# A change to a kernel

A Trainium2 kernel in raw Bass. Each change is traced through the code before it is run; then its result is given, and at the end why.

## The inputs

From the reference program:

~~~python
D_MODEL = 1024
BATCH = 1
SEQ = 128
DEPTH = 1
DEC_BATCH = 1
DEC_SEQ = 512
PAST_LEN = 128
GRID_W = 64
N_HEADS = 8
KV_HEADS = 2
HEAD_DIM = 128
Q_GROUP = N_HEADS // KV_HEADS
ATTN_WIDTH = N_HEADS * HEAD_DIM
KV_WIDTH = KV_HEADS * HEAD_DIM
WINDOW = 128
BLOCK = 128
ROPE_BASE = 10000.0
ROPE_AXIS_FREQS = HEAD_DIM // 4
LRU_WIDTH = 1024
LRU_BLOCKS = 8
LRU_BLOCK_W = LRU_WIDTH // LRU_BLOCKS
LRU_C = 8.0
CONV_W = 4
CONV_PAD_LEFT = 2
PEER_HEADS = 8
N_KEYS = 128
N_EXPERTS = N_KEYS * N_KEYS
PK_DIM = 256
PK_HALF = PK_DIM // 2
PEER_TOPK = 16
PEER_CHUNK = 128
NORM_EPS = 1e-6
NEG_INF = -1e30
IN_COLS = ATTN_WIDTH + 2 * KV_WIDTH + 2 * LRU_WIDTH + 2 * D_MODEL
IN_SPLITS = (ATTN_WIDTH,
             ATTN_WIDTH + KV_WIDTH,
             ATTN_WIDTH + 2 * KV_WIDTH,
             ATTN_WIDTH + 2 * KV_WIDTH + LRU_WIDTH,
             ATTN_WIDTH + 2 * KV_WIDTH + 2 * LRU_WIDTH,
             ATTN_WIDTH + 2 * KV_WIDTH + 2 * LRU_WIDTH + D_MODEL)
~~~

The reference program's inputs, by name, type and shape:

~~~text
x_prompt: float32 [1, 128, 1024]
x_sample: float32 [1, 512, 1024]
c: float32 [1, 1024]
cache_k: float32 [1, 1, 128, 2, 128]
cache_v: float32 [1, 1, 128, 2, 128]
state_h_fwd: float32 [1, 1, 1024]
state_h_bwd: float32 [1, 1, 1024]
c_ctx: float32 [1024]
norm_attn_g: float32 [1, 1024]
norm_ffn_g: float32 [1, 1024]
final_g: float32 [1024]
w_ada: float32 [1, 1024, 6144]
b_ada: float32 [1, 6144]
w_in: float32 [1, 1024, 5632]
attn_sink: float32 [1, 8]
conv_w: float32 [1, 4, 1024]
conv_b: float32 [1, 1024]
lru_w_a: float32 [1, 2, 8, 128, 128]
lru_b_a: float32 [1, 2, 1024]
lru_w_i: float32 [1, 2, 8, 128, 128]
lru_b_i: float32 [1, 2, 1024]
lru_lambda: float32 [1, 2, 1024]
w_attn_o: float32 [1, 1024, 1024]
w_rnn_o: float32 [1, 1024, 1024]
w_out: float32 [1, 1024, 1024]
peer_w_q: float32 [1, 1024, 2048]
peer_keys: float32 [1, 8, 2, 128, 128]
peer_u: float32 [1, 16384, 1024]
peer_v: float32 [1, 16384, 1024]
~~~

## The kernel

This version passes the check below. Parts that the changes do not touch are left out, as marked.

~~~python
from contextlib import ExitStack
import concourse.bass as bass
from concourse import mybir
ALU = mybir.AluOpType
ACT = mybir.ActivationFunctionType
AX_X = mybir.AxisListType.X
F32 = mybir.dt.float32
U32 = mybir.dt.uint32
P = 128
GELU_C = 0.044715
GELU_S = 0.7978845608028654
NEG_BIG = -3.0e38
class Chain:
# ... lines 14 to 19 left out
    def wait(self, n=None):
        self.eng.wait_ge(self.sem, self.n if n is None else n)
# ... lines 22 to 24 left out
def hybrid_step(nc, ins, outs, ada_scratch):
    y_prompt, y_sample, new_k, new_v, new_hf, new_hb = outs
    D = ins["w_in"].shape[1]
    KD = D // P
    HD = ins["cache_k"].shape[-1]
    NKV = ins["cache_k"].shape[-2]
    NH = ins["attn_sink"].shape[-1]
    G = NH // NKV
    KVW = NKV * HD
    LB = ins["lru_w_a"].shape[2]
    HP = ins["peer_keys"].shape[1] * 2
    PH = HP // 2
    NKEY = ins["peer_keys"].shape[3]
    TOPK = 16
    SLOTS = PH * TOPK
    EPS = 1e-6
    SCALE = float(HD) ** -0.5
    TC = 256
# ... lines 43 to 48 left out
    TOK = [ins["x_prompt"].shape[1], ins["x_sample"].shape[1]]
    NT = [n // P for n in TOK]
    CH0 = [0, NT[0]]
    NCH = sum(NT)
    PHASES = (0, 1)
    CTX = TOK[1]
    bank, use, order = {}, {}, []
    bank_uses = [0] * 8
    def unit(key, b):
        bank[key] = b
        bank_uses[b] += 1
        use[key] = bank_uses[b]
        order.append(key)
# ... lines 62 to 72 left out
    assert len(ada_lru) == LB
    for i, n in enumerate(ada_first):
        unit(("ada", n), i % 4)
    unit(("mod",), 4)
    def norm1_units(ph):
        for t in range(NT[ph]):
            for i in range(2):
                unit((ph, "xt", t, i), 2 * (t % 2) + i)
    for ph in PHASES:
        if ph == 0:
            norm1_units(0)
        def gates(j):
            for g in range(4):
                unit((ph, "gate", j, g), 4 + g)
        def output_units(a, o):
            for m in range(KD):
                unit((ph, o, m), 4 + m % 4)
                if m + AHEAD < KD:
                    unit((ph, a, m + AHEAD), m % AHEAD)
        for j in range(LB):
            unit((ph, "xr", j), 2 * (j % 2))
# ... lines 94 to 100 stand in the diff
                gates(j - 1)
# ... lines 102 to 107 stand in the diff
            unit((ph, "kt"), 1)
        for h in range(NH):
            unit((ph, "q", h), 4 + h % G)
        qs = quads(ph)
        for h in range(G):
            unit((ph, "s", qs[0], h), h)
        for i, q in enumerate(qs):
            if i + 1 < len(qs):
                for h in range(G):
                    unit((ph, "s", qs[i + 1], h), h)
            unit((ph, "o", q), 6)
            if i == len(qs) - 1:
                unit((ph, "ga", 0), 0)
            for h in range(G):
                unit((ph, "pt", q, h), 4 + h % 2)
            if i:
                unit((ph, "ot", qs[i - 1]), 7)
        unit((ph, "ga", 1), 1)
        unit((ph, "ot", qs[-1]), 7)
        for m in range(2, AHEAD):
            unit((ph, "ga", m), m)
# ... lines 129 to 137 left out
        h2_units(NT[ph] - 1)
        if ph == 0:
            norm1_units(1)
        ada_after = {3 * i + 3: n for i, n in enumerate(ada_topk)}
        for hp in range(HP):
            unit((ph, "pq", hp), 4 + hp % 2)
            if hp:
                unit((ph, "sc", hp - 1), (hp - 1) % 2)
                if ph == 0 and hp in ada_after:
                    unit(("ada", ada_after[hp]), 2)
        unit((ph, "sc", HP - 1), (HP - 1) % 2)
        if ph == 0:
            unit(("state",), 7)
    WR = 4
    tiles, last_unit = [], {}
    def tile(key, unit_key):
        tiles.append(key)
        last_unit[key] = unit_key
    tile(("keys",), ("keys", HP // 4 - 1))
    for n in ada_first:
        tile(("ada", n), ("ada", n))
    for ph in PHASES:
# ... lines 160 to 165 stand in the diff
                    tile((ph, a, m + AHEAD), (ph, a, m + AHEAD + 1))
        for j in range(0, LB, 2):
            tile((ph, "xr", j), (ph, "xr", j + 1))
            tile((ph, "xg", j), (ph, "xg", j + 1))
            if ph == 0:
                for n in ada_lru[j:j + 2]:
# ... lines 172 to 178 stand in the diff
            tile((ph, "v"), (ph, "kv"))
        for h in range(0, NH, 2):
            tile((ph, "q", h), (ph, "q", h + 1))
        output_tiles("ga", "ao")
        for n in range(D // TC):
            tile((ph, "out", n), (ph, "mix", n, NT[ph] - 1))
        for i in range(0, HP, 2):
            tile((ph, "pq", i), (ph, "pq", i + 1))
# ... lines 187 to 194 stand in the diff
        if key[0] == "ada":
            w, c = ins["w_ada"][0], key[1] * TC
        else:
            ph, what, i = (*key, 0)[:3]
            w_in = ins["w_in"][0]
            w, c = {
                "xr": (w_in, C_XR + i * P), "xg": (w_in, C_XG + i * P),
                "gr": (w_in, C_GR + i * P), "ga": (w_in, C_GA + i * P),
                "k": (w_in, C_K), "v": (w_in, C_V), "q": (w_in, C_Q + i * P),
                "ro": (ins["w_rnn_o"][0], i * P), "ao": (ins["w_attn_o"][0], i * P),
                "out": (ins["w_out"][0], i * TC), "pq": (ins["peer_w_q"][0], i * P),
            }[what]
        return w.rearrange("(k p) n -> p k n", p=P)[:, :, c:c + TC]
    RING = 18
    C1 = CH0[1]
    steps = [[("u", C1)]] + [[("u", c + 1), ("v", c)] for c in range(C1, NCH - 1)] + [[("v", NCH - 1)]]
    DIAGS = 4
    SOFT_LAG = 22
    FRONT_V = SLOTS // 2
    PIECES = PH + 4
    EARLY_SLOTS, EARLY = 6, 36
    EARLY_ROWS = 2
    late_v = SLOTS - FRONT_V
    first_turns = [("u", C1, k) for k in range(EARLY)]
    for i in range(SLOTS - EARLY):
        first_turns.append(("u", C1, EARLY + i))
        n0, n1 = (j * late_v // (SLOTS - EARLY) for j in (i, i + 1))
        first_turns += [("v", 0, FRONT_V + k) for k in range(n0, n1)]
    step_turns = [first_turns] + [[(*step[n % len(step)], n // len(step)) for n in range(len(step) * SLOTS)]
                                  for step in steps[1:]]
    turns = [turn for part in step_turns for turn in part]
    diffs_at, begin = {}, 0
    for step, part in zip(steps, step_turns):
        done = EARLY_ROWS * (2 * PH - 2) if begin == 0 else 0
        if step[0][0] == "u" and step[0][1] + 1 < NCH:
# ... lines 230 to 254 stand in the diff
        by.append("tensor" if table == "v" and (c < NCH - 1 or k % 2 == 0) else "vector")
        taken[by[-1]] += 1
        count_after.append(taken[by[-1]])
    slot_of = [n % EARLY_SLOTS for n in range(EARLY)]
    slot_of += [(EARLY_SLOTS + n) % RING for n in range(len(turns) - EARLY)]
    held_before, fills, landings = [], [0] * RING, []
    holder = [None] * RING
    for n, r in enumerate(slot_of):
        held_before.append(holder[r])
        holder[r] = n
        fills[r] += 1
        landings.append(16 * fills[r])
# ... lines 267 to 273 stand in the diff
            return ctx.enter_context(nc.sbuf_tensor(name, shape, dt))
        def sem(name):
            return ctx.enter_context(nc.semaphore(name))
        N1 = TOK[1]
        TILE = KD * TC
        big = sb("big", [P, WR * TILE + 2 * KD * N1])
        w_tile = [big[:, s * TILE:(s + 1) * TILE].rearrange("p (k n) -> p k n", k=KD) for s in range(WR)]
        keys_tile = big[:, slot[("keys",)] * TILE:(slot[("keys",)] + 1) * TILE].rearrange("p (i d) -> p i d", i=HP)
        o_h = WR * TILE
        hT = big[:, o_h:o_h + KD * N1].rearrange("p (k n) -> p k n", k=KD)
        featT = big[:, o_h + KD * N1:o_h + 2 * KD * N1].rearrange("p (k n) -> p k n", k=KD)
        mix_region = sb("mix_region", [P, KD * N1])
        mixT = mix_region[:, :].rearrange("p (k n) -> p k n", k=KD)
        lru_w = mix_region[:, :].rearrange("p (w n e) -> p w n e", w=4, n=LB)
        top_v = mix_region[:, 0:4 * HP * TOPK].rearrange("p (t h k) -> p t h k", t=4, h=HP)
        top_i = mix_region[:, 4 * HP * TOPK:8 * HP * TOPK].bitcast(U32).rearrange("p (t h k) -> p t h k", t=4, h=HP)
        acc = [mix_region[:, (2 + i) * D:(3 + i) * D] for i in range(2)]
        assert 8 * HP * TOPK <= 2 * D
# ... lines 292 to 320 left out
        v_sb = attn[:, at_v:at_cos].rearrange("p (t n) -> p t n", n=KVW)
# ... lines 322 to 331 left out
        gf_row = sb("gf_row", [P, 2, D])
        final_row = sb("final_row", [P, D])
# ... lines 334 to 336 left out
        sp = sb("sp", [P, 8, 2 * LB])
        half_b = sb("half_b", [P, 4 * LB])
        nq = NKV * (NT[0] + NT[1])
        q_max, q_neg, q_dif, q_sum, q_es, q_tot, q_inv = (
            sb(n, [P, nq, G]) for n in ("q_max", "q_neg", "q_dif", "q_sum", "q_es", "q_tot", "q_inv"))
        nrm = sb("nrm", [P, 3 * NCH, 8])
        state = sb("state", [P, 2 * LB])
        state_out = sb("state_out", [2 * LB, P])
        eidx = sb("eidx", [P, NCH, SLOTS], U32)
        gw = sb("gw", [P, NCH, SLOTS])
        iota16 = sb("iota16", [P, TOPK])
        best = sb("best", [P, 3, SLOTS])
        pos = sb("pos", [P, 3, SLOTS], U32)
        sel = sb("sel", [P, 4, SLOTS])
        it_f = sb("it_f", [P, HP, TOPK])
        sred = sb("sred", [P, 2, PH])
        dots = sb("dots", [P, SLOTS])
# ... lines 354 to 359 stand in the diff
        ring += [big[:, i * D:(i + 1) * D] for i in range(WR * TILE // D)]
        ring += [big[:, o_h + KD * N1 + i * D:o_h + KD * N1 + (i + 1) * D] for i in range(KD * N1 // D)]
        assert len(ring) == RING
        late2 = mix_region[:, 2 * D:4 * D].rearrange("p (h n) -> p h n", h=HP)
        late34 = big[:, o_h:o_h + KD * N1].rearrange("p (t h n) -> p t h n", t=2, h=HP)
        psum = [ctx.enter_context(nc.psum_tensor(f"bank{b}", [P, 512], F32)) for b in range(8)]
        def ps(key):
            return psum[bank[key]]
        bank_full = [sem(f"bank_full{b}") for b in range(8)]
        bank_free = [sem(f"bank_free{b}") for b in range(8)]
        tile_full = [sem(f"tile_full{s}") for s in range(WR)]
# ... lines 371 to 392 left out
        row0_in = [sem(f"row0_in{r}") for r in range(RING0)]
        slot0_used, sums0_done = sem("slot0_used"), sem("sums0_done")
# ... lines 395 to 410 left out
        def values_done(eng, Q, h):
            if h >= 2:
                eng.wait_ge(o_part, (G - 1) * Q + h - 1)
            elif Q:
                eng.wait_ge(bank_full[bank[o_units[Q - 1]]], use[o_units[Q - 1]])
        @block.sync
        def _(sp_):
# ... lines 418 to 422 left out
                (V_BA, ins["lru_b_a"].rearrange("o d (r x) -> (o d r) x", x=P)),
                (V_BI, ins["lru_b_i"].rearrange("o d (r x) -> (o d r) x", x=P)),
                (V_CW, ins["conv_w"].rearrange("o d (r x) -> (o d r) x", x=P)),
                (V_CB, ins["conv_b"].rearrange("o (r x) -> (o r) x", x=P)),
                (V_SF, ins["state_h_fwd"].rearrange("b o (r x) -> (b o r) x", x=P)),
                (V_SF + KD, ins["state_h_bwd"].rearrange("b o (r x) -> (b o r) x", x=P)),
            ):
# ... lines 430 to 438 stand in the diff
            load_tile(("keys",))
            sp_.dma_start(cos_sb[:, :], ins["rope_cos"]).then_inc(consts_in, 16)
            sp_.dma_start(sin_sb[:, :], ins["rope_sin"]).then_inc(consts_in, 16)
            sp_.dma_start(mask[:, :, :], ins["mask"].rearrange("p (i n) -> p i n", n=P)).then_inc(consts_in, 16)
            sp_.dma_start(iota16[:, :], ins["iota16"]).then_inc(consts_in, 16)
            sp_.dma_start(sink[:, :], ins["attn_sink"].partition_broadcast(P).rearrange("p o h -> p (o h)")).then_inc(consts_in, 16)
            sp_.dma_start(ktok[:, :], ins["cache_k"][0, 0].rearrange("s h d -> s (h d)")).then_inc(kctx_in, 16)
            sp_.dma_start(v_sb[:, NT[1], :], ins["cache_v"][0, 0].rearrange("s h d -> s (h d)")).then_inc(kctx_in, 16)
            sp_.dma_start(b_ada, ins["b_ada"][0:1, :].partition_broadcast(2).rearrange("p o n -> p (o n)")).then_inc(bada_in, 16)
            sp_.dma_start(ada_late[2], ins["b_ada"][0:1, 2 * D:4 * D].partition_broadcast(2)
                          .rearrange("p o (c n) -> p (o c) n", c=2)).then_inc(bada_in, 16)
            sp_.dma_start(ada_late[5], ins["b_ada"][0:1, 5 * D:6 * D].partition_broadcast(2)).then_inc(bada_in, 16)
            sp_.dma_start(x_all[:, 0:NT[0], :], ins["x_prompt"][0].rearrange("(t p) d -> p t d", p=P)).then_inc(x_in, 16)
            sp_.dma_start(x_all[:, NT[0]:NCH, :], ins["x_sample"][0].rearrange("(t p) d -> p t d", p=P)).then_inc(x_in, 16)
            def load_lru():
                for w, name in enumerate(("lru_w_a", "lru_w_i")):
# ... lines 455 to 461 left out
            sp_.dma_start(ada_scratch[:, 0:2 * D], ada_sb[:, 0:2 * D]).then_inc(ada_saved, 16)
            sp_.wait_ge(ada_saved, 16)
            for ci in range(2):
                sp_.dma_start(mod_rows[2 * KD * ci:2 * KD * (ci + 1), :],
                              ada_scratch[ci, 0:2 * D].rearrange("(r x) -> r x", x=P)).then_inc(mod_in, 16)
            load_tile((0, "xr", 0))
            sp_.wait_ge(ada_ready, len(ada_first))
            sp_.dma_start(ada_scratch[:, 4 * D:5 * D], ada_sb[:, 4 * D:5 * D]).then_inc(ada_saved, 16)
            sp_.wait_ge(ada_saved, 32)
            for ph in PHASES:
                lo = tiles.index((0, "xr", 0)) + 1 if ph == 0 else tiles.index((1, "xr", 0))
                hi = tiles.index((1, "xr", 0)) if ph == 0 else len(tiles)
                for key in tiles[lo:hi]:
                    if key == (1, "xr", 4):
# ... lines 476 to 478 left out
                        sp_.dma_start(ada_scratch[:, 5 * D:6 * D], h2_all[0:2, C1, :]).then_inc(ada_saved, 16)
                        sp_.wait_ge(ada_saved, 64)
                        sp_.dma_start(gf_row[:, 0, :], ada_scratch[0, 5 * D:6 * D].partition_broadcast(P)).then_inc(final_in, 16)
                    if key == (0, "ro", 2):
                        sp_.wait_ge(ada_ready, len(ada_first) + len(ada_lru))
                        sp_.dma_start(ada_scratch[:, 2 * D:4 * D].rearrange("p (c n) -> p c n", c=2), ada_late[2])\
                            .then_inc(ada_saved, 16)
                    if key == (ph, "out", 0):
                        sp_.wait_ge(attn_ready, NKV * sum(NT[:ph + 1]))
                        if ph == 0:
                            sp_.wait_ge(ada_saved, 48)
# ... lines 490 to 495 stand in the diff
                        sp_.dma_start(new_k[0, 0].rearrange("s h d -> s (h d)"), ktok[:, :]).then_inc(saved, 16)
                        sp_.dma_start(new_v[0, 0].rearrange("s h d -> s (h d)"), v_sb[:, 0, :]).then_inc(saved, 16)
                        sp_.wait_ge(saved, 32)
            sp_.wait_ge(sums0_done, 1)
            sp_.dma_start(gf_row[:, 1, :], ada_scratch[1, 5 * D:6 * D].partition_broadcast(P)).then_inc(final_in, 16)
            sp_.dma_start(final_row[:, :], ins["final_g"].partition_broadcast(P)).then_inc(final_in, 16)
            sp_.wait_ge(state_turned, 1)
            sp_.dma_start(new_hf[0, 0].rearrange("(r x) -> r x", x=P), state_out[0:LB, :]).then_inc(saved, 16)
            sp_.dma_start(new_hb[0, 0].rearrange("(r x) -> r x", x=P), state_out[LB:2 * LB, :]).then_inc(saved, 16)
            for c in range(NCH):
                dst = y_prompt[0, c * P:(c + 1) * P, :] if c < NT[0] else y_sample[0, (c - NT[0]) * P:(c - NT[0] + 1) * P, :]
                sp_.wait_ge(y_ready, c + 1)
                sp_.dma_start(dst, x_all[:, c, :]).then_inc(saved, 16)
            sp_.wait_ge(saved, 16 * (4 + NCH))
        @block.tensor
        def _(pe):
            todo = list(order)
            stage = [0]
            def open_unit(key):
                assert todo.pop(0) == key, key
                if use[key] > 1:
                    pe.wait_ge(bank_free[bank[key]], use[key] - 1)
                return ps(key)
            def close_unit(key, last):
                last.then_inc(bank_full[bank[key]], 1)
            def arrived(key):
                pe.wait_ge(tile_full[slot[key]], 16 * fill[key])
                return w_tile[slot[key]]
# ... lines 524 to 537 left out
            for i in range(HP // 4):
                u = open_unit(("keys", i))
                for k in range(4):
                    last = nc.tensor.transpose(u[:, k * P:(k + 1) * P], keys_tile[:, 4 * i + k, :], ident[:, :])
# ... lines 542 to 544 left out
            for kv in range(NKV):
                last = nc.tensor.transpose(u[:, kv * P:(kv + 1) * P], ktok[:, kv * P:(kv + 1) * P], ident[:, :])
# ... lines 547 to 549 left out
            def adaln(n):
                w = arrived(("ada", n))
                u = open_unit(("ada", n))
                for k in range(KD):
                    last = nc.tensor.matmul(u[0:2, 0:TC], cond[:, k, :], w[:, k, :], start=(k == 0), stop=(k == KD - 1))
# ... lines 555 to 561 left out
            for ph in PHASES:
                N = TOK[ph]
                def feature_unit(key, w, col, src, n=N):
                    u = open_unit(key)
                    for k in range(KD):
                        last = nc.tensor.matmul(u[:, 0:n], w[:, k, col:col + P], src[:, k, 0:n],
                                                start=(k == 0), stop=(k == KD - 1))
                    close_unit(key, last)
                def norm1(ph):
                    for t in range(NT[ph]):
                        pe.wait_ge(xn_ready, var1(ph, t) + 1)
                        for i in range(2):
                            u = open_unit((ph, "xt", t, i))
                            for k in range(4):
                                last = nc.tensor.transpose(u[:, k * P:(k + 1) * P],
                                                           xn[t % 2][:, (4 * i + k) * P:(4 * i + k + 1) * P], ident[:, :])
                            close_unit((ph, "xt", t, i), last)
# ... lines 579 to 581 left out
                def gates(j):
                    if j == 0:
                        pe.wait_ge(lru_in, 64 * (ph + 1))
                    pe.wait_ge(xc_ready, LB * ph + j + 1)
                    for g in range(4):
                        d, w = g // 2, g % 2
                        u = open_unit((ph, "gate", j, g))
                        close_unit((ph, "gate", j, g), nc.tensor.matmul(
                            u[:, 0:N], lru_w[:, 2 * w + d, j, :], xc[j % 2][:, 0:N], start=True, stop=True))
                for j in range(LB):
                    wr, wg = arrived((ph, "xr", j - j % 2)), arrived((ph, "xg", j - j % 2))
                    feature_unit((ph, "xr", j), wr, (j % 2) * P, hT)
                    feature_unit((ph, "xg", j), wg, (j % 2) * P, hT)
# ... lines 595 to 608 stand in the diff
                        gates(j - 1)
                gates(LB - 1)
                stage_left()
                def merge_gate(a, m):
                    feature_unit((ph, a, m), arrived((ph, a, m - m % 2)), (m % 2) * P, hT)
                def outputs(a, o):
                    for m in range(KD):
                        feature_unit((ph, o, m), arrived((ph, o, m - m % 2)), (m % 2) * P, featT)
                        if m + AHEAD < KD:
# ... lines 618 to 623 stand in the diff
                    wk_, wv_ = arrived((ph, "k")), arrived((ph, "v"))
                    u = open_unit((ph, "kv"))
                    for w, o in ((wk_, 0), (wv_, KVW)):
                        for k in range(KD):
                            last = nc.tensor.matmul(u[:, o:o + KVW], hT[:, k, 0:P], w[:, k, :],
                                                    start=(k == 0), stop=(k == KD - 1))
                    close_unit((ph, "kv"), last)
                    pe.wait_ge(v_ready, 2)
                    u = open_unit((ph, "kt"))
                    for kv in range(NKV):
                        last = nc.tensor.transpose(u[:, kv * P:(kv + 1) * P], ktok[:, kv * P:(kv + 1) * P], ident[:, :])
                    close_unit((ph, "kt"), last)
                for h in range(0, NH, 2):
                    w = arrived((ph, "q", h))
                    feature_unit((ph, "q", h), w, 0, hT)
                    feature_unit((ph, "q", h + 1), w, P, hT)
                end_stage()
                def window(n):
                    return (0, 0) if ph == 0 else (max(n - 1, 0), min(n + 1, NT[ph] - 1))
                def score_units(q):
# ... lines 644 to 646 left out
                    for h in range(G):
# ... lines 648 to 650 left out
                        last = nc.tensor.matmul(u[:, 0:win], qh, kT[:, kv, lo * P:lo * P + win], start=True, stop=True)
                        if ph:
                            last = nc.tensor.matmul(u[:, win:win + P], qh, kT[:, kv, CTX:CTX + P], start=True, stop=True)
                        close_unit(key, last)
                def turn_values(i):
                    q = qs[i]
                    Q = NKV * CH0[ph] + i
                    pe.wait_ge(o_ready, Q + 1)
                    u = open_unit((ph, "ot", q))
                    for h in range(G):
                        last = nc.tensor.transpose(u[:, h * P:(h + 1) * P], o_sb[Q % 2][:, h * P:(h + 1) * P], ident[:, :])
# ... lines 662 to 664 left out
                for i, q in enumerate(qs):
                    n, kv = q
                    Q = NKV * CH0[ph] + i
# ... lines 668 to 674 left out
                    def values(h):
                        pe.wait_ge(pT_ready[h % 2], G // 2 * Q + h // 2 + 1)
                        for i_, b in enumerate(blocks):
                            last = nc.tensor.matmul(o[:, h * P:(h + 1) * P], pT[h % 2][:, i_ * P:(i_ + 1) * P],
# ... lines 679 to 682 left out
                        else:
                            last.then_inc(o_part, 1)
                    for h in range(G):
# ... lines 686 to 688 left out
                        for i_ in range(len(blocks)):
                            last = nc.tensor.transpose(u[:, i_ * P:(i_ + 1) * P],
# ... lines 691 to 702 left out
                pe.wait_ge(attn_ready, NKV * sum(NT[:ph + 1]))
# ... lines 704 to 706 left out
                def turn_h2(t):
                    pe.wait_ge(xn_ready, var2(ph, t) + 1)
                    for i in range(2):
                        u = open_unit((ph, "h2", t, i))
                        for k in range(4):
                            f = (4 * i + k) * P
                            last = nc.tensor.transpose(u[:, k * P:(k + 1) * P], h2_all[:, CH0[ph] + t, f:f + P], ident[:, :])
                        close_unit((ph, "h2", t, i), last)
                for t in range(NT[ph]):
                    for n in range(D // TC):
# ... lines 717 to 719 left out
                        for k in range(KD):
                            last = nc.tensor.matmul(u[:, 0:TC], mixT[:, k, t * P:(t + 1) * P], w[:, k, :],
# ... lines 722 to 729 left out
                def scores(hp):
                    pe.wait_ge(pq_ready, HP * ph + hp + 1)
                    u = open_unit((ph, "sc", hp))
                    for t in range(NT[ph]):
                        last = nc.tensor.matmul(u[:, t * P:(t + 1) * P], pq_sb[hp % 2][:, t * P:(t + 1) * P],
# ... lines 735 to 746 left out
                if ph == 0:
                    pe.wait_ge(state_ready, 2 * LB)
# ... lines 749 to 751 left out
            for turn, (table, c, k) in enumerate(turns):
# ... lines 753 to 758 left out
                pe.wait_ge(row_in[r], landings[turn])
                for i in range(2):
                    last = nc.tensor.matmul(psum[2 * (c % 2) + i][:, :], diag[:, (n - 1) % DIAGS, :],
                                            ring[r][:, i * 512:(i + 1) * 512], start=(k == first_by_tensor[c]), stop=(k == last_by_tensor[c]))
                last.then_inc(row_used["tensor"], 1)
# ... lines 764 to 766 left out
        def _(act):
            chain = Chain(act, act_chain)
            stage = [0]
            def full(key):
                act.wait_ge(bank_full[bank[key]], use[key])
                return ps(key)
# ... lines 773 to 777 left out
            def run(out, in_, func, **kw):
                return nc.scalar.activation(out, in_, func, **kw)
# ... lines 780 to 782 left out
            run(silu_t[:, :], vcols[:, 0:2 * KD], ACT.Tanh, scale=0.5).then_inc(silu_half, 1)
            act.wait_ge(lam_abs, 1)
            run(sp[:, 1, :], sp[:, 0, :], ACT.Exp, scale=-1.0).then_inc(lam_exp, 1)
# ... lines 786 to 788 left out
            act.drain().then_inc(bank_free[bank[("kctx",)]], 1)
            act.drain().then_inc(bank_free[bank[("vcols",)]], 1)
            end_stage()
            def soft(c):
                act.wait_ge(bestdiff, c + 1)
                run(best[:, 1, :], best[:, 1, :], ACT.Exp).then_inc(soft_ready, 1)
            def gelu_dots(c):
                act.wait_ge(dots_ready, c + 1)
                run(gel[:, :], dots[:, :], ACT.Square).then_inc(gsq_ready, 1)
                act.wait_ge(gcub_ready, c + 1)
                run(gel[:, :], gel[:, :], ACT.Tanh, scale=GELU_C * GELU_S).then_inc(gt_ready, 1)
            def final(c):
                act.wait_ge(fvar_ready, c + 1)
                run(nrm[:, 2 * NCH + c, 2:3], nrm[:, 2 * NCH + c, 1:2], ACT.Sqrt).then_inc(fstd_ready, 1)
            for ph in PHASES:
                N = TOK[ph]
                def norm1(ph):
                    for t in range(NT[ph]):
                        v = var1(ph, t)
                        act.wait_ge(var_ready, v + 1)
                        run(nrm[:, v, 2:3], nrm[:, v, 1:2], ACT.Sqrt).then_inc(std_ready, 1)
                    for t in range(NT[ph]):
                        for i in range(2):
                            u = full((ph, "xt", t, i))
                            for k in range(4):
                                f = 4 * i + k
                                last = run(hT[:, f, t * P:(t + 1) * P], u[:, k * P:(k + 1) * P], ACT.Identity,
                                           scale=mod_a[:, ph, f:f + 1], bias=mod_b[:, ph, f:f + 1])
                            last.then_inc(bank_free[bank[(ph, "xt", t, i)]], 1)
# ... lines 818 to 820 left out
                def gelu_in(j):
                    u = full((ph, "xg", j))
                    run(featT[:, j, 0:N], u[:, 0:N], ACT.Square).then_inc(sq_ready, 1)
                    act.wait_ge(cub_ready, LB * ph + j + 1)
                    run(featT[:, j, 0:N], featT[:, j, 0:N], ACT.Tanh, scale=GELU_C * GELU_S).then_inc(gtanh_ready, 1)
                gelu_in(0)
                for j in range(LB):
# ... lines 828 to 838 stand in the diff
                        u = full((ph, "gate", j, 2 * d))
                        run(lt[d][:, 0:N], u[:, 0:N], ACT.Tanh, scale=0.5,
                            bias=half_b[:, d * LB + j:d * LB + j + 1]).then_inc(bank_free[bank[(ph, "gate", j, 2 * d)]], 1)
                        u = full((ph, "gate", j, 2 * d + 1))
                        run(lti[d][:, 0:N], u[:, 0:N], ACT.Tanh, scale=0.5,
                            bias=half_b[:, (2 + d) * LB + j:(2 + d) * LB + j + 1])\
                            .then_inc(bank_free[bank[(ph, "gate", j, 2 * d + 1)]], 1)
                    for d in range(2):
                        i = d * LB + j
                        act.wait_ge(bank_free[bank[(ph, "gate", j, 2 * d + 1)]], use[(ph, "gate", j, 2 * d + 1)])
                        chain.mark(run(lth[d][:, 0:N], lt[d][:, 0:N], ACT.Tanh, scale=sp[:, 7, i:i + 1], bias=sp[:, 7, i:i + 1]))
                        chain.mark(run(la[d][:, 0:N], lt[d][:, 0:N], ACT.Exp, scale=sp[:, 5, i:i + 1], bias=sp[:, 5, i:i + 1]))
                        run(le[d][:, 0:N], lt[d][:, 0:N], ACT.Exp, scale=sp[:, 6, i:i + 1], bias=sp[:, 6, i:i + 1])\
                            .then_inc(e2_ready, 1)
                    for d in range(2):
# ... lines 854 to 859 stand in the diff
                        if m >= 2:
                            act.wait_ge(mix_ready, i - 1)
                        u = full((ph, a, m))
                        chain.link(run(wk(2 + m % 2)[:, 0:N], u[:, 0:N], ACT.Tanh, scale=0.5))
                        act.drain().then_inc(bank_free[bank[(ph, a, m)]], 1)
                        act.drain().then_inc(rg_ready, 1)
                merge("gr", 0)
                if ph == 0:
                    u = full((ph, "kt"))
                    chain.link(run(kT[:, :, 0:P], u[:, 0:KVW].rearrange("p (h s) -> p h s", h=NKV), ACT.Identity))
                    act.drain().then_inc(bank_free[bank[(ph, "kt")]], 1)
                    for h in range(NH):
                        u = full((ph, "q", h))
                        run(featT[:, h, 0:N], u[:, 0:N], ACT.Identity).then_inc(bank_free[bank[(ph, "q", h)]], 1)
# ... lines 874 to 877 left out
                def width(n):
                    return P if ph == 0 else (min(n + 1, NT[ph] - 1) - max(n - 1, 0) + 2) * P
                def exps(i):
                    Q = NKV * CH0[ph] + i
                    W = width(qs[i][0])
                    act.wait_ge(neg_ready, Q + 1)
                    run(q_es[:, Q, :], q_dif[:, Q, :], ACT.Exp).then_inc(act_chain, 1)
# ... lines 885 to 890 left out
                for i, q in enumerate(qs):
                    n, kv = q
                    Q = NKV * CH0[ph] + i
                    W = width(n)
                    for h in range(G):
                        u = full((ph, "pt", q, h))
                        values_done(act, Q, h)
                        run(pT[h % 2][:, 0:W], u[:, 0:W], ACT.Identity).then_inc(pT_ready[h % 2], 1)
                        act.wait_ge(pT_ready[h % 2], G // 2 * Q + h // 2 + 1)
                        act.drain().then_inc(bank_free[bank[(ph, "pt", q, h)]], 1)
                    if i + 1 < len(qs):
                        exps(i + 1)
                    for j in ([i - 1] if i else []) + ([i] if i == len(qs) - 1 else []):
                        q = qs[j]
                        u = full((ph, "ot", q))
                        run(featT[:, q[1] * G:(q[1] + 1) * G, q[0] * P:(q[0] + 1) * P],
                            u[:, :].rearrange("p (h s) -> p h s", h=G), ACT.Identity).then_inc(attn_ready, 1)
                        act.drain().then_inc(bank_free[bank[(ph, "ot", q)]], 1)
                end_stage()
                merge("ga", KD)
                for t in range(NT[ph] + 1):
                    if t < NT[ph]:
                        v = var2(ph, t)
                        act.wait_ge(var_ready, v + 1)
                        run(nrm[:, v, 2:3], nrm[:, v, 1:2], ACT.Sqrt).then_inc(std_ready, 1)
                    for i in range(2 if t else 0):
                        u = full((ph, "h2", t - 1, i))
                        run(featT[:, 4 * i:4 * i + 4, (t - 1) * P:t * P], u[:, :].rearrange("p (k s) -> p k s", k=4),
                            ACT.Identity).then_inc(bank_free[bank[(ph, "h2", t - 1, i)]], 1)
# ... lines 920 to 922 left out
                def spread(hp):
# ... lines 924 to 926 left out
                    run(scores_now[hp % 2], u[:, 0:P], ACT.Identity).then_inc(score_ready, 1)
                    run(late2[:, hp, :], u[:, P:2 * P], ACT.Identity)
                    run(late34[:, :, hp, :], u[:, 2 * P:4 * P].rearrange("p (t n) -> p t n", t=2), ACT.Identity)\
                        .then_inc(bank_free[bank[(ph, "sc", hp)]], 1)
                for hp in range(HP):
                    u = full((ph, "pq", hp))
                    if hp >= 2:
                        s = (ph, "sc", hp - 2)
                        act.wait_ge(bank_full[bank[s]], use[s])
                    chain.link(run(pq_sb[hp % 2][:, 0:N], u[:, 0:N], ACT.Identity))
                    act.drain().then_inc(bank_free[bank[(ph, "pq", hp)]], 1)
# ... lines 938 to 945 left out
            def diags(t0, t1):
                for turn in range(t0, t1):
                    table, c, k = turns[turn]
# ... lines 949 to 953 left out
                    run(diag[:, n % DIAGS, :], ident[:, :], ACT.Identity, scale=gw[:, c, k:k + 1]).then_inc(diag_ready, 1)
            soft(C1)
            first = 0
            for step, part in zip(steps, step_turns):
                v_chunk = [c for table, c in step if table == "v"]
                u_chunk = [c for table, c in step if table == "u"]
                for c in v_chunk:
                    act.wait_ge(gw_ready, c - C1 + 1)
# ... lines 962 to 977 left out
        def _(dve):
# ... lines 979 to 982 left out
            def full(key):
                dve.wait_ge(bank_full[bank[key]], use[key])
                return ps(key)
            def free(key):
                dve.drain().then_inc(bank_free[bank[key]], 1)
# ... lines 988 to 1032 left out
            def add_bias(n):
# ... lines 1034 to 1040 left out
                V.tensor_tensor(out, u[0:2, 0:TC], bias, ALU.add).then_inc(ada_ready, 1)
# ... lines 1042 to 1054 left out
            def serve(n):
                for _ in range(n):
                    s_ = served[0]
                    if s_ is None or s_ == SLOTS + FRONT_V or (s_ == SLOTS and not gelu0[0]):
                        return
                    r = s_ % RING0
                    dve.wait_ge(row0_in[r], 16 * (s_ // RING0 + 1))
                    if s_ < SLOTS:
                        V.tensor_tensor_reduce(ring0[r], ring0[r], h2_all[:, 0, :], 1.0, 0.0, ALU.mult, ALU.add,
                                               dots[:, s_:s_ + 1]).then_inc(slot0_used, 1)
                    else:
                        a_, w_ = acc0[s_ % 2], gw[:, 0, s_ - SLOTS:s_ - SLOTS + 1]
                        if s_ < SLOTS + 2:
                            V.tensor_scalar(a_, ring0[r], w_, None, ALU.mult).then_inc(slot0_used, 1)
                        else:
                            dve.wait_ge(slot0_used, RING0 + s_ - 1)
                            V.scalar_tensor_tensor(a_, ring0[r], w_, a_, ALU.mult, ALU.add).then_inc(slot0_used, 1)
                    served[0] += 1
            next_turn = [0]
            def rows(n):
                for turn in range(next_turn[0], next_turn[0] + n):
                    table, c, k = turns[turn]
# ... lines 1077 to 1079 left out
                    if table == "u":
                        dve.wait_ge(row_in[r], landings[turn])
                        V.tensor_tensor_reduce(ring[r], ring[r], h2_all[:, c, :], 1.0, 0.0, ALU.mult, ALU.add,
                                               dots[:, k:k + 1]).then_inc(row_used["vector"], 1)
                    else:
                        a_ = acc[k // 2 % 2]
                        if k >= 4:
                            dve.wait_ge(row_used["vector"], count_after[turn - 4])
                        dve.wait_ge(row_in[r], landings[turn])
# ... lines 1089 to 1091 left out
            def gelu_dots(c):
                if c == 0:
                    serve(SLOTS)
                    dve.wait_ge(slot0_used, RING0 + SLOTS)
# ... lines 1096 to 1184 left out
            for ph in PHASES:
                N = TOK[ph]
                def norm1(ph):
                    for t in range(NT[ph]):
                        v = var1(ph, t)
                        if t >= 2:
                            u = (ph, "xt", t - 2, 1)
                            dve.wait_ge(bank_full[bank[u]], use[u])
# ... lines 1193 to 1208 left out
                def conv(j):
# ... lines 1210 to 1213 left out
                    if j >= 2:
                        s = (ph, "gate", j - 2, 3)
                        dve.wait_ge(bank_full[bank[s]], use[s])
# ... lines 1217 to 1235 left out
                for j in range(LB):
# ... lines 1237 to 1255 left out
                    if ph == 0:
                        V.tensor_copy(state[:, j:j + 1], lt[0][:, N - 1:N]).then_inc(state_ready, 1)
                        V.tensor_copy(state[:, LB + j:LB + j + 1], lt[1][:, 0:1]).then_inc(state_ready, 1)
# ... lines 1259 to 1281 left out
                if ph == 0:
                    u = full((ph, "kv"))
                    V.tensor_copy(ktok[:, :], u[:, 0:KVW]).then_inc(v_ready, 1)
                    V.tensor_copy(v_sb[:, 0, :], u[:, KVW:2 * KVW]).then_inc(v_ready, 1)
# ... lines 1286 to 1294 left out
                def soft(q):
                    n = q[0]
                    kv = q[1]
                    Q = NKV * CH0[ph] + quads(ph).index(q)
# ... lines 1299 to 1317 left out
                for i, q in enumerate(qs):
                    Q = NKV * CH0[ph] + i
# ... lines 1320 to 1322 left out
                    serve(4)
# ... lines 1324 to 1326 left out
                    u = full((ph, "o", q))
                    if Q >= 2:
                        prev = ot_units[Q - 2]
                        dve.wait_ge(bank_full[bank[prev]], use[prev])
                    V.tensor_tensor(o_sb[Q % 2].rearrange("p (h d) -> p h d", h=G),
                                    u[:, :].rearrange("p (h d) -> p h d", h=G),
                                    q_inv[:, Q, :].unsqueeze(2).to_broadcast([P, G, P]), ALU.mult).then_inc(o_ready, 1)
                    dve.wait_ge(o_ready, Q + 1)
                    free((ph, "o", q))
                    serve(2)
# ... lines 1337 to 1342 stand in the diff
                    c = CH0[ph] + t
                    for n in range(D // TC):
                        u = full((ph, "mix", n, t))
                        x = x_all[:, c, n * TC:(n + 1) * TC]
                        link(V.scalar_tensor_tensor(mix_tmp[:, 0:TC], u[:, 0:TC], 0.5, gate_row[:, n * TC:(n + 1) * TC],
                                                    ALU.mult, ALU.mult))
                        free((ph, "mix", n, t))
                        link(V.tensor_tensor(x, x, mix_tmp[:, 0:TC], ALU.add))
                        serve(2)
                    if ph and t == 1:
                        serve(2 * SLOTS)
                        dve.wait_ge(slot0_used, RING0 + SLOTS + FRONT_V)
# ... lines 1355 to 1391 left out
                if ph == 0:
                    routed(0)
                    dve.drain().then_inc(slot0_used, RING0)
# ... lines 1395 to 1412 left out
            for step, part in zip(steps, step_turns):
# ... lines 1414 to 1425 left out
                for table, c in step:
                    if table == "u":
                        dve.wait_ge(row_used["vector"], count_after[u_end[c]])
# ... lines 1429 to 1439 left out
        def _(pool):
# ... lines 1441 to 1444 left out
            pool.wait_ge(head_ready, PH)
            for n in range(SLOTS + FRONT_V):
                r = n % RING0
                pool.wait_ge(slot0_used, n + 1)
                fetch("u" if n < SLOTS else "v", 0, n % SLOTS, ring0[r], row0_in[r])
            pool.wait_ge(slot0_used, RING0 + SLOTS + FRONT_V)
            for turn, (table, c, k) in enumerate(turns):
                r, before = slot_of[turn], held_before[turn]
                if table == "u" and k % TOPK == 0:
                    pool.wait_ge(head_ready, PH * c + k // TOPK + 1)
# ... lines 1455 to 1474 left out
    before = np.where(k >= q, 0.0, -1e30).astype(np.float32)
    after = np.where(k <= q, 0.0, -1e30).astype(np.float32)
# ... lines 1477 to 1483 left out
def kernel(**inputs):
# ... lines 1485 to 1492 left out
    for name, a in given.items():
        arrays[f"in_{name}_dram"] = a
        ins[name] = nc.dram_tensor(f"in_{name}_dram", a.shape, _mybir.dt.from_np(a.dtype), kind="ExternalInput").ap()
    for i, (shape, dtype) in enumerate(_OUTS):
        dt = _mybir.dt.from_np(_np.dtype(dtype))
        outs.append(nc.dram_tensor(f"out_{i}_dram", shape, dt, kind="ExternalOutput").ap())
# ... lines 1499 to 1502 left out
~~~

## The check

Each version is built for the chip and then run in the instruction-level simulator with its race detector on. The run must end, and the outputs must be finite and agree with the reference within bounds. A version can fail by a data race, a semaphore race, a deadlock, NaN or inf, wrong values, a read of memory that it has not written, or a refusal by the build. The simulator fills memory that was never written with NaN and refuses most reads of bytes that still belong to an earlier tile.

## Change 1, to the kernel above

~~~diff
--- before.py
+++ after.py
@@ -94,7 +94,6 @@
             unit((ph, "xg", j), 2 * (j % 2) + 1)
             if ph and j >= LB - NKV:
                 unit((ph, "k", j - LB + NKV), 2 * ((j + 1) % 2))
-                unit((ph, "v", j - LB + NKV), 2 * ((j + 1) % 2) + 1)
             if ph == 0:
                 unit(("ada", ada_lru[j]), 7)
             if j:
@@ -102,6 +101,9 @@
         gates(LB - 1)
         for m in range(AHEAD):
             unit((ph, "gr", m), m % AHEAD)
+        if ph:
+            for i in range(NT[1] // 2):
+                unit((ph, "v", i), 4 + i)
         output_units("gr", "ro")
         if ph == 0:
             unit((ph, "kv"), 0)
@@ -160,6 +162,8 @@
         def output_tiles(a, o):
             for m in range(0, AHEAD, 2):
                 tile((ph, a, m), (ph, a, m + 1))
+            if ph and a == "gr":
+                tile((ph, "v"), (ph, "v", NT[1] // 2 - 1))
             for m in range(0, KD, 2):
                 tile((ph, o, m), (ph, o, m + 1))
                 if m + AHEAD < KD:
@@ -172,7 +176,6 @@
                     tile(("ada", n), ("ada", n))
         if ph:
             tile((ph, "k"), (ph, "k", NKV - 1))
-            tile((ph, "v"), (ph, "v", NT[1] // 2 - 1))
         output_tiles("gr", "ro")
         if ph == 0:
             tile((ph, "k"), (ph, "kv"))
@@ -187,8 +190,14 @@
             for hp in (i, i + 1):
                 if ph == 0 and hp in ada_after:
                     tile(("ada", ada_after[hp]), ("ada", ada_after[hp]))
-    slot = {key: i % WR for i, key in enumerate(tiles)}
-    fill = {key: i // WR + 1 for i, key in enumerate(tiles)}
+    WR1 = 3
+    slot, fill, fills_of, in_slot, tile_before = {}, {}, [0] * WR, [None] * WR, {}
+    front_at, out_at = tiles.index((1, "xr", 0)), tiles.index((1, "out", D // TC - 1))
+    for i, key in enumerate(tiles):
+        b = i % WR if i < front_at else (i - front_at) % WR1 if i < out_at else WR1 if i == out_at else (i - out_at - 1) % WR
+        fills_of[b] += 1
+        slot[key], fill[key], tile_before[key] = b, fills_of[b], in_slot[b]
+        in_slot[b] = key
     def tile_source(key):
         if key == ("keys",):
             return ins["peer_keys"][0].rearrange("h t n d -> n (h t) d")
@@ -230,25 +239,6 @@
             diffs_at[step[0][1] + 1] = begin + done + (len(part) - done) * PH // PIECES
         begin += len(part)
     u_end = {c: n for n, (table, c, k) in enumerate(turns) if table == "u" and k == SLOTS - 1}
-    PIECES = PH + 4
-    EARLY_SLOTS, EARLY = 6, 36
-    EARLY_ROWS = 2
-    late_v = SLOTS - FRONT_V
-    first_turns = [("u", C1, k) for k in range(EARLY)]
-    for i in range(SLOTS - EARLY):
-        first_turns.append(("u", C1, EARLY + i))
-        n0, n1 = (j * late_v // (SLOTS - EARLY) for j in (i, i + 1))
-        first_turns += [("v", 0, FRONT_V + k) for k in range(n0, n1)]
-    step_turns = [first_turns] + [[(*step[n % len(step)], n // len(step)) for n in range(len(step) * SLOTS)]
-                                  for step in steps[1:]]
-    turns = [turn for part in step_turns for turn in part]
-    diffs_at, begin = {}, 0
-    for step, part in zip(steps, step_turns):
-        done = EARLY_ROWS * (2 * PH - 2) if begin == 0 else 0
-        if step[0][0] == "u" and step[0][1] + 1 < NCH:
-            diffs_at[step[0][1] + 1] = begin + done + (len(part) - done) * PH // PIECES
-        begin += len(part)
-    u_end = {c: n for n, (table, c, k) in enumerate(turns) if table == "u" and k == SLOTS - 1}
     taken = {"vector": 0, "tensor": 0}
     by, count_after = [], []
     for table, c, k in turns:
@@ -267,7 +257,8 @@
     last_by_tensor = {c: k for (table, c, k), b in zip(turns, by) if b == "tensor"}
     first_by_tensor = {c: SLOTS - len([1 for (_, c_, _), b in zip(turns, by) if b == "tensor" and c_ == c])
                        if c == 0 else 0 for c in last_by_tensor}
-    RING0 = 5
+    RING0 = 7
+    FRONT_ROWS = SLOTS + FRONT_V
     assert NT[0] == 1
     with ExitStack() as ctx:
         def sb(name, shape, dt=F32):
@@ -354,6 +345,7 @@
         gel = sb("gel", [P, SLOTS])
         ring0_more = sb("ring0_more", [P, 2, D])
         ring0 = [h2_all[:, c, :] for c in range(C1 + 1, NCH)] + [ring0_more[:, i, :] for i in range(2)]
+        ring0 += [big[:, WR1 * TILE + i * D:WR1 * TILE + (i + 1) * D] for i in range(2)]
         assert len(ring0) == RING0
         acc0 = [gf_row[:, 1, :], final_row[:, :]]
         ring = [attn[:, i * D:(i + 1) * D] for i in range(4)] + [ring0_more[:, i, :] for i in range(2)]
@@ -430,9 +422,8 @@
                 sp_.dma_start(vrows[r0:r0 + src.shape[0], :], src).then_inc(vrows_in, 16)
             sp_.dma_start(ident[:, :], ins["ident"]).then_inc(consts_in, 16)
             def load_tile(key):
-                i = tiles.index(key)
-                if i >= WR:
-                    u = last_unit[tiles[i - WR]]
+                if tile_before[key] is not None:
+                    u = last_unit[tile_before[key]]
                     sp_.wait_ge(bank_full[bank[u]], use[u])
                 dst = keys_tile if key == ("keys",) else w_tile[slot[key]]
                 sp_.dma_start(dst, tile_source(key)).then_inc(tile_full[slot[key]], 16)
@@ -490,6 +481,8 @@
                         for row, c in ((gate_row, 2), (scale_row, 4), (shift_row, 3)):
                             sp_.dma_start(row, ada_scratch[ph, c * D:(c + 1) * D].partition_broadcast(P)).then_inc(rows_in, 16)
                         sp_.dma_start(ffn_row, ins["norm_ffn_g"][0].partition_broadcast(P)).then_inc(rows_in, 16)
+                    if key == tiles[out_at]:
+                        sp_.wait_ge(slot0_used, RING0 + FRONT_ROWS)
                     load_tile(key)
                     if key == (0, "ga", 0):
                         sp_.wait_ge(v_ready, 2)
@@ -595,14 +588,6 @@
                     if ph and j >= LB - NKV:
                         i = j - LB + NKV
                         feature_unit((ph, "k", i), arrived((ph, "k")), i * P, hT)
-                        wv_ = arrived((ph, "v"))
-                        u = open_unit((ph, "v", i))
-                        for t in range(2):
-                            for k in range(KD):
-                                last = nc.tensor.matmul(u[:, t * KVW:(t + 1) * KVW],
-                                                        hT[:, k, (2 * i + t) * P:(2 * i + t + 1) * P], wv_[:, k, :],
-                                                        start=(k == 0), stop=(k == KD - 1))
-                        close_unit((ph, "v", i), last)
                     if ph == 0:
                         adaln(ada_lru[j])
                     if j:
@@ -618,6 +603,15 @@
                             merge_gate(a, m + AHEAD)
                 for m in range(AHEAD):
                     merge_gate("gr", m)
+                for i in range(NT[1] // 2 if ph else 0):
+                    wv_ = arrived((ph, "v"))
+                    u = open_unit((ph, "v", i))
+                    for t in range(2):
+                        for k in range(KD):
+                            last = nc.tensor.matmul(u[:, t * KVW:(t + 1) * KVW],
+                                                    hT[:, k, (2 * i + t) * P:(2 * i + t + 1) * P], wv_[:, k, :],
+                                                    start=(k == 0), stop=(k == KD - 1))
+                    close_unit((ph, "v", i), last)
                 others_left()
                 outputs("gr", "ro")
                 if ph == 0:
@@ -828,11 +822,6 @@
                     B = LB * ph + j
                     if j + 1 < LB:
                         gelu_in(j + 1)
-                    i = j + 1 - (LB - NKV)
-                    if ph and 0 <= i < NKV:
-                        u = full((ph, "v", i))
-                        run(v_sb[:, 2 * i:2 * i + 2, :], u[:, :].rearrange("p (t n) -> p t n", t=2), ACT.Identity)\
-                            .then_inc(bank_free[bank[(ph, "v", i)]], 1)
                     if j:
                         act.wait_ge(lru_done, B)
                     for d in range(2):
@@ -854,6 +843,10 @@
                         act.wait_ge(w_ready, 2 * B + d + 1)
                         run(le[d][:, 0:N], le[d][:, 0:N], ACT.Sqrt, scale=0.25).then_inc(root_ready, 1)
                 end_stage()
+                for i in range(NT[1] // 2 if ph else 0):
+                    u = full((ph, "v", i))
+                    run(v_sb[:, 2 * i:2 * i + 2, :], u[:, :].rearrange("p (t n) -> p t n", t=2), ACT.Identity)\
+                        .then_inc(bank_free[bank[(ph, "v", i)]], 1)
                 def merge(a, j0):
                     for m in range(KD):
                         i = 2 * KD * ph + j0 + m
@@ -1337,6 +1330,7 @@
                 end_stage()
                 serve(16)
                 merge("ga", "ao", KD)
+                serve(2 * SLOTS)
                 dve.wait_ge(rows_in, 64 * (ph + 1))
                 link(V.scalar_tensor_tensor(scale_row, scale_row, 1.0, ffn_row, ALU.add, ALU.mult))
                 for t in range(NT[ph]):
~~~

### Trace

1. Hunks in order.
 - Units: (1,"v",i) leaves banks 3 and 1 inside the LRU loop for banks 4 and 5 after gr 0..3.
 - Tiles: (1,"v") moves behind the first gr tiles, and the old entry goes.
 - `slot`, `fill` and `tile_before`: phase 1 uses weight slots 0..2 until the last "out" tile, which takes slot 3. Later tiles rotate over 4.
 - A second copy of the turns code is deleted.
 - RING0 goes from 5 to 7, and FRONT_ROWS = 128 + 64 = 192. `ring0` gains two rows at `big[:, WR1 * TILE + i * D...]`.
 - `load_tile` waits through `tile_before`. Sync waits `slot0_used` before `tiles[out_at]`.
 - PE and ACT move the v work. DVE gains `serve(2 * SLOTS)` after `merge("ga", "ao", KD)`.

2. Deleted turns code. The removed text from `PIECES = PH + 4` to `u_end` is identical to the copy above it and has the same inputs. `turns`, `diffs_at` and `u_end` keep their values. Closed.

3. Ring size. NT = [1, 4], so C1 = 1 and NCH = 5. `h2_all` chunks 2, 3, 4 give 3 rows, `ring0_more` 2, `big` 2: the assert on 7 holds. TILE = 8·256 = 2048, so the new rows are columns 6144..7167 and 7168..8191, exactly weight slot 3; `o_h` = 8192 is not touched. No SBUF is added, only two semaphores `row0_in5` and `row0_in6`.

4. Ring counting. DVE adds RING0 = 7 by `dve.drain().then_inc(slot0_used, RING0)`. Pool row n waits `n + 1`: rows 0..6 pass at 7; row 7 needs 8, which is op 0, the last user of r = 0. Row 100 (r = 2) needs 101 = 7 + 94, so op 93, also r = 2, has finished. The last row, 191 (r = 2), needs 192, so op 184 is done, again r = 2. DVE waits `16 * (s_ // RING0 + 1)`: for s = 191 that is 16·28, and r = 2 has received rows 2, 9, ..., 191, which is 28 fills. The accumulator wait `RING0 + s_ - 1` covers op s-2, the previous writer of the same `acc0`. Closed.

5. Do the first Pool writes into slot 3 meet a phase 0 weight still being read? Pool waits `head_ready` at PH and then `slot0_used` at 1, which comes from DVE after `routed(0)`. That needs score unit 15 of phase 0. In `order`, every phase 0 "pq" and "ada" unit precedes ("sc", 15), and the Trainium skill states that matmuls start and complete in program order. All reads of slot 3 are therefore over, and the load before them too, since `arrived` waited for it. Closed.

6. Does any phase 1 load hit slot 3 while the ring lives? Counting from front_at: xr/xg 0..7, k 8, gr0 9, gr2 10, v 11, ro0 12, gr4 13, ro2 14, gr6 15, ro4 16, ro6 17, q 18..21, ga0 22, ga2 23, ao0 24, ga4 25, ao2 26, ga6 27, ao4 28, ao6 29, out0..3 30..33. This takes AHEAD as 4; its definition is left out, though `bank m % AHEAD` beside banks 4..7 fits. Indices 0..32 use modulo 3. Of indices 0..33 only index 33 takes slot 3, and sync first waits `slot0_used >= 7 + 192` = 199, the completion of the last DVE user. No increment of `slot0_used` past 199 appears. Closed for a race.

7. Can three slots deadlock the weight stream?
 - k (slot 2) waits xg5; gr0 waits xr7; gr2 waits xg7; v (slot 2) waits k1, issued after xg7.
 - ro0 waits gr1; gr4 waits gr3; ro2 waits v1, which PE issues before ro0.
 - gr6 (slot 0) waits ro1. PE order is ro0, gr4, ro1, gr5, ro2, gr6, so ro1 comes earlier. ro4 waits gr5; ro6 waits ro3.
 - q0 waits gr7; q2 waits ro5; q4 waits ro7; q6 waits q1; ga0 waits q3; ga2 waits q5; ao0 waits q7.
 - ga4 waits ga1; ao2 waits ga3; ga6 waits ao1; ao4 waits ga5; ao6 waits ao3; out0 waits ga7; out1 waits ao5; out2 waits ao7.
 - pq0 waits ("mix",0,3), pq6 (slot 3) waits ("mix",3,3), pq8 waits pq1.
 Each waited unit is ahead in PE order of the first use of the new tile. `fill` is counted per slot, so `tile_full` thresholds match the DMAs. Closed.

8. The sync wait for 199 against DVE. Mix unit (n=3, t=0) needs out3, so DVE must finish all 192 rows before its first wait on that unit. The added `serve(2 * SLOTS)` sits before the t loop. It can loop up to 256 times and stops at 192, but it also returns if `s_ == SLOTS and not gelu0[0]`. Is `gelu0` set by then? The DVE call of `gelu_dots(0)` is in left-out lines. The old `serve(2 * SLOTS)` at t = 1 is followed by a wait for the full count, so the flag is set before that place. The only window that would break the new placement is left-out lines 1355 to 1391 of trip t = 0. On ACT, the quad loop, the merge and the printed part of the t loop have no gelu call; lines 874 to 877, before attention, could hold it, and so could 920 to 922. No printed line shows a cycle, but this is the main residual risk. `serve` itself needs only Pool fetches, which wait only for `slot0_used`. `merge("ga")` needs tiles up to ao6, all ahead of out3 on sync. The `rows_in` loads precede out0. With the flag set, no cycle.

9. Early finish of the front ring: Pool passes 199 sooner and enters `turns`. The first turn is ("u", 1, 0), with `head_ready` at PH·1 + 1, which exists only after phase 1 scores. The attention region is not overwritten earlier. h2 chunks 2..4 still lie behind the t = 1 wait. Closed.

10. PE unit order for v. `order` has gates(7), gr0..3, v0, v1, then ro0, gr4. PE issues `gates(LB - 1)`, `merge_gate` four times, v0, v1, `outputs`. The assert in `open_unit` holds. Removing v from banks 3 and 1 only lowers automatic use counts. Next k1 is on bank 0 and xg7 on bank 3, each with its own free.

11. Banks 4 and 5. v0 waits for the free of gate (7,0), v1 for gate (7,1), both by ACT before its `end_stage()`. ACT then waits v0 full. PE reaches v0 after gr0..3, whose banks 0..3 await k1, xg6, xr7, xg7, not the later ACT merge. `others_left()` comes after v, and ACT's `end_stage()` is before its v copies. No cycle on printed lines. The two groups in one bank are consecutive and use columns 0:256 and 256:512; the second start clears bits only after the first group has ended.

12. Readers of `v_sb`. ro0 is on bank 4 and ro1 on bank 5, so PE waits for the frees carried by the v0 and v1 copies before them, and the attention matmuls come later on PE. The writes cover chunks 0..3; chunk 4 is the cache. The phase 0 store of chunk 0 ended at `sp_.wait_ge(saved, 32)`, before the phase 1 v tile was loaded. hT is still intact, as gr4..7 and q read it afterwards. Closed.

13. Weighing. The riskiest new access is the out3 DMA into slot 3 over ring rows 5 and 6; `sp_.wait_ge(slot0_used, RING0 + FRONT_ROWS)` orders it, and the earlier `serve(2 * SLOTS)` feeds that wait. No fault follows from printed lines; the position of `gelu_dots(0)` leaves a small chance of deadlock. The forecast is a pass.

Verdict before the run: it passes the check (chance of passing: 85 in 100).

### Result

The version passed the check. It also gave the right result on a Trainium2 chip.

## Why change 1 passed

A near version deadlocked:

~~~text
DeadlockException: Deadlock detected!
simulate(): machine quiescent with 10 timeline(s) still parked — deadlock:
  Core 0: DVE waits for PE, PE waits for SP, SP waits for DVE.
  Core 0: DVE is stuck at I-8868 (Max, kernel.py:1178): bank_full1 (Sem101) is 25 and must be >= 26. PE I-1615 (Matmult, kernel.py:747) would add 1, but comes 10 instructions after I-1604, where PE is stuck; 30 more instructions would add to it.
  Core 0: PE is stuck at I-1604 (EventSemaphore, just before kernel.py:579): tile_full0 (Sem116) is 256 and must be >= 272. SP I-225 (DMACopy, kernel.py:448) would add 16, but comes 1 instruction after I-224, where SP is stuck; 13 more instructions would add to it.
[cut]
~~~

From that version to this one (the hunks that bear on the fault; one other is left out):

~~~diff
--- before.py
+++ after.py
@@ -193,7 +193,7 @@
     WR1 = 3
     slot, fill, fills_of, in_slot, tile_before = {}, {}, [0] * WR, [None] * WR, {}
-    n0, n1 = tiles.index((1, "xr", 0)), tiles.index((1, "out", D // TC - 1))
+    front_at, out_at = tiles.index((1, "xr", 0)), tiles.index((1, "out", D // TC - 1))
     for i, key in enumerate(tiles):
-        b = i % WR if i < n0 else (i - n0) % WR1 if i < n1 else WR1 if i == n1 else (i - n1 - 1) % WR
+        b = i % WR if i < front_at else (i - front_at) % WR1 if i < out_at else WR1 if i == out_at else (i - out_at - 1) % WR
         fills_of[b] += 1
         slot[key], fill[key], tile_before[key] = b, fills_of[b], in_slot[b]
@@ -501,5 +482,5 @@
                             sp_.dma_start(row, ada_scratch[ph, c * D:(c + 1) * D].partition_broadcast(P)).then_inc(rows_in, 16)
                         sp_.dma_start(ffn_row, ins["norm_ffn_g"][0].partition_broadcast(P)).then_inc(rows_in, 16)
-                    if key == tiles[n1]:
+                    if key == tiles[out_at]:
                         sp_.wait_ge(slot0_used, RING0 + FRONT_ROWS)
                     load_tile(key)
~~~

The weakest point is the sync wait before the load that reclaims slot 3. `if key == tiles[out_at]:` puts `sp_.wait_ge(slot0_used, RING0 + FRONT_ROWS)`, a wait for 7 + 192 = 199, before phase 1's last "out" tile. By then `serve(2 * SLOTS)` before the `t` loop can finish the front rows.

The near version named the index `n1`. The turns loop later runs `n0, n1 = (j * late_v // (SLOTS - EARLY) for j in (i, i + 1))`. Its last trip, i = 91, leaves n0 = 63 and n1 = 64. `slot` and `fill` were already built, but the later test became `key == tiles[64]`. With `i % WR`, tile 64 is slot 0, fill 17, which matches the message: `tile_full0` is 256 and must be 272.

SP waited for DVE, PE for that tile, and DVE for a score bank (likely in phase 0). DVE's first `slot0_used` increments follow `routed(0)`, so the cycle is closed. The deciding rule is in the code: a Python name rebound before its later use. `front_at` and `out_at` are not rebound in any printed line. The surviving turns copy still rebinds `n0, n1`, harmlessly, and dropping the duplicate was not the cure.

The trace in hindsight. The forecast was right. Steps 6 and 8 decided it: slot 3 is reloaded only after 199, and the early `serve` can supply that count. The slot, fill and ring counts recompute, among them 28 fills for r = 2 and pq0 at index 34 of phase 1. The trace took `out_at` at its value without asking whether the name survives the turns code, which is where the near version broke. Step 8 rested on left-out lines for the place of `gelu_dots(0)`, and step 7 on an unseen AHEAD; the pass settles the doubt about a deadlock in step 8.

To carry over. When a builder function computes an index early and tests it again much later, as with the tile that carries a new wait, search every line between for a rebinding of that name, tuple assignments inside loops included, and recompute which key the test really selects.
